# A change to a kernel

A Trainium2 kernel in Tile. Each change is traced through the code before it is run; then its result is given, and at the end why.

## The inputs

From the reference program:

~~~python
D_MODEL = 1024
BATCH = 1
SEQ = 512
DEPTH = 1
CHUNK = 64
Q_BLOCK = 128
HEAD_DIM = 64
H_DIFF = 4
H_FOX = 6
H_CHUNK = 6
N_PREV_CHUNKS = 8
REL_CLIP = 128
D_FF = 2816
CONV_WIDTH = 3
PLE_DIM = 256
EPS = 1e-6
NEG_INF = -1e30
W_DIFF = H_DIFF * HEAD_DIM
W_FOX = H_FOX * HEAD_DIM
W_CHUNK = H_CHUNK * HEAD_DIM
MIX_WIDTH = W_DIFF + W_FOX + W_CHUNK
IN_SIZES = (W_DIFF,) * 5 + (W_FOX,) * 3 + (H_FOX,) + (W_CHUNK,) * 3
IN_COLS = sum(IN_SIZES)
IN_SPLITS = tuple(int(c) for c in np.cumsum(IN_SIZES)[:-1])
ALIBI_SLOPES = tuple(2.0 ** (-8.0 * (h + 1) / H_DIFF) for h in range(H_DIFF))
kernel_name = "hymba_style_chunk_causal_hybrid_block"
_drawn_inputs = setup_inputs
def setup_inputs(seed: int = 0) -> dict:
    key = jax.random.key(seed)
    ks = jax.random.split(key, 20)
    f32 = jnp.float32
    nrm = lambda k, shape, s: jax.random.normal(k, shape, f32) * s
    gain = lambda k, shape: 1.0 + 0.05 * jax.random.normal(k, shape, f32)
    return {
        "x": jax.random.normal(ks[0], (BATCH, SEQ, D_MODEL), f32),
        "p": jax.random.normal(ks[1], (DEPTH, BATCH, SEQ, PLE_DIM), f32),
        "ln_mix": gain(ks[2], (DEPTH, D_MODEL)),
        "w_in": nrm(ks[3], (DEPTH, D_MODEL, IN_COLS), D_MODEL ** -0.5),
        "qk_gain": gain(ks[4], (DEPTH, 6, HEAD_DIM)),
        "lam_params": nrm(ks[5], (DEPTH, 4, HEAD_DIM), 0.1),
        "subln_gain": gain(ks[6], (DEPTH, HEAD_DIM)),
        "fgate_bias": jax.random.uniform(ks[7], (DEPTH, H_FOX), f32, 1.0, 4.0),
        "rel_bias": nrm(ks[8], (DEPTH, H_CHUNK, 2 * REL_CLIP + 1), 0.1),
        "w_out": nrm(ks[9], (DEPTH, MIX_WIDTH, D_MODEL), MIX_WIDTH ** -0.5),
        "ln_ffn": gain(ks[10], (DEPTH, D_MODEL)),
        "w_up": nrm(ks[11], (DEPTH, D_MODEL, 2 * D_FF), D_MODEL ** -0.5),
        "conv_w": nrm(ks[12], (DEPTH, CONV_WIDTH, 2 * D_FF), CONV_WIDTH ** -0.5),
        "conv_b": nrm(ks[13], (DEPTH, 2 * D_FF), 0.02),
        "w_down": nrm(ks[14], (DEPTH, D_FF, D_MODEL), D_FF ** -0.5),
        "ln_ple": gain(ks[15], (DEPTH, D_MODEL)),
        "w_ple_gate": nrm(ks[16], (DEPTH, D_MODEL, D_MODEL), D_MODEL ** -0.5),
        "w_ple_proj": nrm(ks[17], (DEPTH, PLE_DIM, D_MODEL), PLE_DIM ** -0.5),
    }
def setup_inputs(seed=0):
    import zlib
    import numpy as np
    out = dict(_drawn_inputs(seed))
    spreads = {}
    factors = {'subln_gain': 2.674, 'rel_bias': 8.0, 'conv_b': 4.475, 'ln_ple': 21.549}
    for name, (base, spread) in spreads.items():
        noise = np.random.default_rng([zlib.crc32(name.encode()), seed]).standard_normal(out[name].shape)
        drawn = base * np.exp(spread * noise) if base else spread * noise
        out[name] = __import__('jax').numpy.asarray(drawn.astype(out[name].dtype))
    for name, factor in factors.items():
        out[name] = (out[name] * factor).astype(out[name].dtype)
    return out
~~~

## The kernel

This version passes the check below.

~~~python
from contextlib import ExitStack
import concourse.bass as bass
import concourse.tile as tile
from concourse import mybir
from concourse.masks import make_identity
from concourse._compat import with_exitstack
F32 = mybir.dt.float32
F32R = mybir.dt.float32r
BF16 = mybir.dt.bfloat16
AF = mybir.ActivationFunctionType
ALU = mybir.AluOpType
AX = mybir.AxisListType
P = 128
D = 1024
S = 512
NT = S // P
KD = D // P
HD = 64
FF = 2816
NF = FF // P
PLE = 256
EPS = 1e-6
NEG = -1e30
CLIP = 128
NREL = 2 * CLIP + 1
LAM0 = 0.2
SLOPES = [2.0 ** (-8.0 * (h + 1) / 4) for h in range(4)]
IN_COLS = 3590
@with_exitstack
def kernel_body(ctx: ExitStack, tc: tile.TileContext, x, p, ln_mix, w_in, qk_gain,
                             lam_params, subln_gain, fgate_bias, rel_bias, w_out, ln_ffn, w_up,
                             conv_w, conv_b, w_down, ln_ple, w_ple_gate, w_ple_proj, out):
    nc = tc.nc
    x = x[0]
    p = p[0, 0]
    out = out[0]
    w_in, w_out, w_up, w_down = w_in[0], w_out[0], w_up[0], w_down[0]
    w_ple_gate, w_ple_proj = w_ple_gate[0], w_ple_proj[0]
    def f32(ap):
        return ap.bitcast(F32)
    cp = ctx.enter_context(tc.tile_pool(name="cp", bufs=1))
    dp = ctx.enter_context(tc.tile_pool(name="dp", bufs=1, space=bass.MemoryType.DRAM))
    ps = ctx.enter_context(tc.tile_pool(name="ps", bufs=1, space=bass.MemoryType.PSUM))
    class PE:
        pinned = False
        def matmul(self, *a, **k):
            ins = nc.tensor.matmul(*a, **k)
            if self.pinned:
                tc.keep_in_program_order(ins)
        def transpose(self, *a, **k):
            ins = nc.tensor.transpose(*a, **k)
            if self.pinned:
                tc.keep_in_program_order(ins)
    pe = PE()
    def bank(tag, name):
        return ps.tile([P, 512], F32, tag=tag, bufs={"z": 2, "s": 2, "t": 3, "o": 1}[tag], name=name)
    h = cp.tile([P, NT, D], F32, tag="h", name="h")
    Th = [cp.tile([P, 4, S], F32R, tag=f"Th{g}", name=f"Th{g}") for g in range(2)]
    Tl = [cp.tile([P, 4, S], F32R, tag=f"Tl{g}", name=f"Tl{g}") for g in range(2)]
    ident = cp.tile([P, P], F32, tag="ident", name="ident")
    make_identity(nc, ident)
    nhalf = cp.tile([P, 8], F32, tag="nhalf", name="nhalf")
    nc.vector.memset(nhalf, -0.5)
    onec = cp.tile([P, 1], F32, tag="onec", name="onec")
    nc.vector.memset(onec, 1.0)
    rstd = cp.tile([P, NT, 4], F32, tag="rstd", name="rstd")
    WARM = 6
    cols0 = cp.tile([P, 104], F32, tag="cols0", name="cols0")
    cols1 = cp.tile([P, 96], F32, tag="cols1", name="cols1")
    def load_gain(pool, tag, rtag, bufs, vec, name):
        g = pool.tile([P, D], F32, tag=tag, bufs=bufs, name=name)
        row = pool.tile([1, D], F32, tag=rtag, bufs=bufs, name=name + "_row")
        nc.sync.dma_start(out=row, in_=vec.unsqueeze(0))
        nc.gpsimd.partition_broadcast(g, row)
        return g
    pi = ctx.enter_context(tc.tile_pool(name="pi", bufs=1))
    W = {"pool": pi, "n": 768, "raw": 4, "hi": 8, "lo": 8}
    def load_w(src_fn, nk, m, n, name, eng=nc.vector, gain=None, later=False):
        wp, we = W["pool"], W["n"]
        raw = wp.tile([P, we], F32, tag="wraw", bufs=W["raw"], name=f"{name}_r")
        for dst, src in src_fn(raw):
            nc.sync.dma_start(out=dst, in_=src)
        hi = wp.tile([P, we], F32R, tag="whi", bufs=W["hi"], name=f"{name}_h")
        lo = wp.tile([P, we], F32R, tag="wlo", bufs=W["lo"], name=f"{name}_l")
        hv, lv = (t[:, : nk * n].rearrange("p (k c) -> p k c", k=nk) for t in (hi, lo))
        rv = raw[:, : nk * m].rearrange("p (k c) -> p k c", k=nk)
        if later:
            def split():
                nc.scalar.copy(hv[:, :, :m], rv)
                eng.tensor_tensor(out=lv[:, :, :m], in0=rv, in1=f32(hv[:, :, :m]), op=ALU.subtract)
                return hv, lv
            return split
        if gain is not None and eng is nc.gpsimd:
            for k in range(nk):
                eng.tensor_scalar(rv[:, k], rv[:, k], gain[:, k : k + 1], 1.0, ALU.mult, ALU.mult)
        if gain is None or eng is nc.gpsimd:
            nc.scalar.copy(hv[:, :, :m], rv)
            eng.tensor_tensor(out=lv[:, :, :m], in0=rv, in1=f32(hv[:, :, :m]), op=ALU.subtract)
        else:
            for k in range(nk):
                hk, lk, rk = (v[:, k, :m] for v in (hv, lv, rv))
                nc.scalar.activation(hk, rk, AF.Copy, scale=gain[:, k : k + 1])
                nc.vector.scalar_tensor_tensor(lk, rk, gain[:, k : k + 1], f32(hk), ALU.mult, ALU.subtract)
        return hv, lv
    def load_rect(w, k0, nk, c0, ncol, name, eng=nc.vector, gain=None):
        rows = w[k0 * P : (k0 + nk) * P, c0 : c0 + ncol].rearrange("(k p) c -> p k c", p=P)
        return load_w(lambda raw: [(raw[:, : nk * ncol].rearrange("p (k c) -> p k c", k=nk), rows)],
                      nk, ncol, ncol, name, eng, gain)
    def mm3(acc, ah, al, bh, bl, first, last):
        pe.matmul(acc, ah, bh, start=first, stop=False)
        pe.matmul(acc, ah, bl, start=False, stop=False)
        pe.matmul(acc, al, bh, start=False, stop=last)
    def token_stats(t, src, junk):
        r = rstd[:, t, :]
        nc.scalar.activation(junk, src, AF.Square, accum_out=r[:, 0:1])
        nc.gpsimd.tensor_scalar(r[:, 1:2], r[:, 0:1], 1.0 / D, EPS, ALU.mult, ALU.add)
        nc.gpsimd.tensor_tensor(out=r[:, 2:3], in0=r[:, 1:2], in1=nhalf[:, 0:1], op=ALU.pow)
        nc.gpsimd.tensor_scalar(r[:, 3:4], r[:, 2:3], r[:, 2:3], 1.0 / HD, ALU.mult, ALU.mult)
    def split_cols(src, t, g, name, gain=None):
        pt = bank("t", f"{name}_t{t}_{g}")
        for k in range(4):
            pe.transpose(pt[:, k * P : (k + 1) * P], src[:, k * P : (k + 1) * P], ident)
        v = pt.rearrange("p (k c) -> p k c", k=4)
        dh = Th[g][:, :, t * P : (t + 1) * P]
        dl = Tl[g][:, :, t * P : (t + 1) * P]
        if gain is None:
            nc.scalar.copy(dh, v)
            nc.vector.tensor_tensor(out=dl, in0=v, in1=f32(dh), op=ALU.subtract)
            return
        gk = [gain[:, 4 * g + k : 4 * g + k + 1] for k in range(4)]
        for k in range(4):
            nc.scalar.activation(dh[:, k], v[:, k], AF.Copy, scale=gk[k])
        for k in range(4):
            nc.vector.scalar_tensor_tensor(dl[:, k], v[:, k], gk[k], f32(dh[:, k]), ALU.mult, ALU.subtract)
    def tcol(T, k, t):
        return T[k // 4][:, k % 4, t * P : (t + 1) * P]
    p1 = tc.tile_pool(name="p1", bufs=1, side="right")
    ap = p1.__enter__()
    oall = ap.tile([P, 6, S], F32, tag="oall", name="oall")
    def in_w(c0, stride, ngrp, extra, name, pool_kk=()):
        n = ngrp * P + extra
        m = ngrp * P
        res = []
        for kk in range(KD // 2):
            def fn(raw, kk=kk):
                v = raw[:, : 2 * m].rearrange("p (k g c) -> p k g c", k=2, g=ngrp)
                return [(v[:, k], bass.AP(w_in.tensor, w_in.offset + (2 * kk + k) * P * IN_COLS + c0,
                                          [[IN_COLS, P], [stride, ngrp], [1, P]])) for k in range(2)]
            def load(later=False, kk=kk, fn=fn):
                if later:
                    return load_w(fn, 2, m, n, f"{name}_{kk}", nc.vector, None, True)
                hi, lo = load_w(fn, 2, m, n, f"{name}_{kk}", nc.gpsimd if kk in pool_kk else nc.vector)
                if extra:
                    src = wfg[:, 2 * kk : 2 * kk + 2, :]
                    nc.scalar.copy(hi[:, :, m:n], src)
                    nc.vector.tensor_tensor(out=lo[:, :, m:n], in0=src, in1=f32(hi[:, :, m:n]), op=ALU.subtract)
                return hi, lo
            res.append(load)
        return res, n
    def load_x(t, c=slice(0, D)):
        nc.sync.dma_start(out=h[:, t, c], in_=x[t * P : (t + 1) * P, c])
    gmix = cp.tile([P, KD], F32, tag="gmix", name="gmix")
    gmix_r = oall[0:KD, 2, NREL : NREL + P]
    nc.scalar.dma_start(out=gmix_r, in_=ln_mix[0].rearrange("(k p) -> k p", p=P))
    nc.scalar.preload_act_table_set("natural_log_exp_and_others")
    first_w, _ = in_w(0, 512, 3, 0, "A0")
    load_x(0, slice(0, S))
    first_w = [first_w[0](True), load_x(0, slice(S, D)), *(w(True) for w in first_w[1:])]
    del first_w[1]
    for t in range(1, NT):
        load_x(t)
    pe.pinned = True
    wm = bank("t", "warm")
    for _ in range(WARM):
        pe.transpose(wm[:, 0:P], ident, ident)
    pe.transpose(wm[:, P : P + KD], gmix_r, ident[0:KD, 0:KD])
    nc.scalar.copy(gmix, wm[:, P : P + KD])
    def first_norm(t):
        for g in range(2):
            split_cols(h[:, t, g * S : (g + 1) * S], t, g, "n1", gmix)
            yield
        token_stats(t, h[:, t, :], ap.tile([P, D], BF16, tag="e3", bufs=2, name=f"n1_sq{t}"))
    with tc.manual_schedule(engines={mybir.EngineType.Activation, mybir.EngineType.DVE}):
        n0 = first_norm(0)
        next(n0)
        ws0 = [first_w[0]()]
        for _ in range(WARM):
            pe.transpose(wm[:, 0:P], ident, ident)
        next(n0)
        ws0 += [w() for w in first_w[1:]]
        for _ in n0:
            pass
    first_w = ws0
    rows0 = ap.tile([P, P], F32, tag="e0", bufs=2, name="rows0")
    rows1 = ap.tile([P, P], F32, tag="e0", bufs=2, name="rows1")
    nc.vector.memset(rows0, 0.0)
    nc.vector.memset(rows1, 0.0)
    tc.keep_in_program_order(nc.gpsimd.dma_start(out=rows0[0:6, :].rearrange("r (j c) -> r j c", j=2),
                        in_=bass.AP(qk_gain.tensor, qk_gain.offset, [[HD, 6], [0, 2], [1, HD]])))
    tc.keep_in_program_order(nc.gpsimd.dma_start(out=rows0[6:7, :].rearrange("r (j c) -> r j c", j=2),
                        in_=bass.AP(subln_gain.tensor, subln_gain.offset, [[HD, 1], [0, 2], [1, HD]])))
    tc.keep_in_program_order(nc.gpsimd.dma_start(out=rows0[8:96, :], in_=conv_w[0, 0:2].rearrange("w (f p) -> (w f) p", p=P)))
    tc.keep_in_program_order(nc.gpsimd.dma_start(out=rows0[96:104, :], in_=ln_ple[0].rearrange("(k p) -> k p", p=P)))
    tc.keep_in_program_order(nc.gpsimd.dma_start(out=rows1[8:52, :], in_=conv_w[0, 2].rearrange("(f p) -> f p", p=P)))
    tc.keep_in_program_order(nc.gpsimd.dma_start(out=rows1[52:96, :], in_=conv_b[0].rearrange("(f p) -> f p", p=P)))
    fgb = ap.tile([P, 6], F32, tag="fgb", name="fgb")
    tc.keep_in_program_order(nc.gpsimd.dma_start(out=fgb, in_=bass.AP(fgate_bias.tensor, fgate_bias.offset, [[0, P], [1, 6]])))
    lam_t = ap.tile([P, 4, HD], F32, tag="e1", bufs=2, name="lam_t")
    tc.keep_in_program_order(nc.gpsimd.dma_start(out=lam_t, in_=bass.AP(lam_params.tensor, lam_params.offset, [[0, P], [HD, 4], [1, HD]])))
    relt = oall[0:6, 2, 0:NREL]
    tc.keep_in_program_order(nc.gpsimd.dma_start(out=relt, in_=rel_bias[0]))
    gq = cp.tile([P, 8], F32, tag="gq", name="gq")
    def columns():
        pc = bank("t", "pc")
        pe.transpose(pc[:, 0:P], rows0, ident)
        pe.transpose(pc[:, P : 2 * P], rows1, ident)
        nc.vector.tensor_copy(cols0, pc[:, 0:104])
        nc.vector.tensor_copy(cols1, pc[:, P : P + 96])
        nc.gpsimd.tensor_scalar(gq[:, 0:6], cols0[:, 0:6], HD ** -0.5, 1.0, ALU.mult, ALU.mult)
        nc.gpsimd.tensor_scalar(gq[:, 6:7], cols0[:, 6:7], 1.0 - LAM0, 1.0, ALU.mult, ALU.mult)
        yield
    lam_p = ap.tile([P, 2, HD], F32, tag="e0", bufs=2, name="lam_p")
    nc.vector.tensor_tensor(out=lam_p[:, 0, :], in0=lam_t[:, 0, :], in1=lam_t[:, 1, :], op=ALU.mult)
    nc.vector.tensor_tensor(out=lam_p[:, 1, :], in0=lam_t[:, 2, :], in1=lam_t[:, 3, :], op=ALU.mult)
    lam_s = ap.tile([P, 4], F32, tag="lams", name="lam_s")
    nc.vector.tensor_reduce(out=lam_s[:, 0:2], in_=lam_p, axis=AX.X, op=ALU.add)
    nc.scalar.activation(lam_s[:, 2:4], lam_s[:, 0:2], AF.Exp)
    nlam = ap.tile([P, 1], F32, tag="nlam", name="nlam")
    nc.vector.tensor_tensor(out=nlam, in0=lam_s[:, 3:4], in1=lam_s[:, 2:3], op=ALU.subtract)
    nc.gpsimd.tensor_scalar(nlam, nlam, -LAM0, 1.0, ALU.add, ALU.mult)
    EU = 640
    rel_x = dp.tile([6, P, 640], F32, tag="rel_x", name="rel_x")
    def rel_tables():
        ec = ap.tile([6, EU - NREL], F32, tag="e2", bufs=2, name="ec")
        nc.vector.memset(ec, 0.0)
        nc.vector.tensor_scalar(ec, ec, relt[:, NREL - 1 : NREL], 1.0, ALU.add, ALU.mult)
        er = ap.tile([6, NREL], F32, tag="e2", bufs=2, name="er")
        rev = bass.AP(relt.tensor, relt.offset + NREL - 1, [relt.ap[0], [-1, NREL]])
        nc.vector.tensor_copy(er, rev)
        rel_d = dp.tile([6, EU], F32, tag="rel_d", name="rel_d")
        tc.keep_in_program_order(nc.scalar.dma_start(out=rel_d[:, : EU - NREL], in_=ec))
        tc.keep_in_program_order(nc.scalar.dma_start(out=rel_d[:, EU - NREL :], in_=er))
        tc.keep_in_program_order(nc.scalar.dma_start(out=rel_x, in_=bass.AP(rel_d.tensor, rel_d.offset, [[EU, 6], [0, P], [1, EU]])))
        yield
    dist = oall[:, 5, :]
    tc.keep_in_program_order(
        nc.gpsimd.iota(dist, [[-1, S]], base=384, channel_multiplier=1, allow_small_or_imprecise_dtypes=True))
    nc.vector.scalar_tensor_tensor(dist, dist, -1.0, dist, ALU.mult, ALU.max)
    bones = oall[:, 4, 0:P]
    nc.gpsimd.memset(bones, 0.0)
    nc.gpsimd.memset(bones[0:HD, 0:HD], 1.0)
    nc.gpsimd.memset(bones[HD:P, HD:P], 1.0)
    wfg = ap.tile([P, KD, 6], F32, tag="wfg", name="wfg")
    tc.keep_in_program_order(nc.gpsimd.dma_start(out=wfg, in_=w_in[:, 2432:2438].rearrange("(k p) c -> p k c", p=P)))
    fg = oall[:, 3, :].rearrange("p (t c) -> p t c", t=NT)
    nc.vector.memset(fg, 0.0)
    def qk_zn(z, zn, t, name):
        sq = ap.tile([P, 2 * P], F32, tag="sq", bufs=1, name=f"{name}_sq{t}")
        nc.scalar.activation(sq, z[:, 0 : 2 * P], AF.Square)
        rs = ap.tile([P, 8], F32, tag="rs", bufs=3, name=f"{name}_rs{t}")
        nc.vector.tensor_reduce(out=rs[:, 0:4], in_=sq.rearrange("p (g c) -> p g c", c=HD), axis=AX.X, op=ALU.add)
        nc.gpsimd.tensor_scalar(rs[:, 0:4], rs[:, 0:4], rstd[:, t, 3:4], EPS, ALU.mult, ALU.add)
        nc.gpsimd.tensor_tensor(out=rs[:, 4:8], in0=rs[:, 0:4], in1=nhalf[:, 0:4], op=ALU.pow)
        nc.vector.scalar_tensor_tensor(zn[:, t, :].rearrange("p (g c) -> p g c", c=HD),
                                       z[:, 0 : 2 * P].rearrange("p (g c) -> p g c", c=HD), rstd[:, t, 2:3],
                                       rs[:, 4:8].unsqueeze(2).broadcast_to([P, 4, HD]), ALU.mult, ALU.mult)
    def feature_cols(zn, j, name):
        pt = bank("t", f"{name}_p")
        for t in range(NT):
            pe.transpose(pt[:, t * P : (t + 1) * P], zn[:, t, j * P : (j + 1) * P], ident)
        return pt
    UP, DN = slice(0, HD), slice(HD, P)
    HALF = (UP, DN)
    KL = [[ap.tile([P, S], F32R, tag=f"kl{b}{i}", name=f"kl{b}{i}") for i in range(2)] for b in range(2)]
    KL_FREE = list(KL)
    def key_zeros():
        for b in range(2):
            for i in range(2):
                c = HALF[1 - i]
                tc.keep_in_program_order(nc.gpsimd.tensor_scalar(
                    KL[b][i][c, :], onec[c, :].broadcast_to([HD, S]), 0.0, 1.0, ALU.mult, ALU.mult))
        yield
    def move(dst, src):
        nc.gpsimd.tensor_scalar(dst, f32(src), 1.0, 1.0, ALU.mult, ALU.mult)
    def split_q(zn, g, name):
        pt = feature_cols(zn, 0, name)
        q0, q1 = (ap.tile([P, S], F32R, tag="q", bufs=4, name=f"{name}_q{i}") for i in range(2))
        lo = ap.tile([P, S], F32R, tag="ql", bufs=1, name=f"{name}_ql")
        nc.scalar.activation(q0, pt, AF.Identity, scale=g)
        nc.vector.scalar_tensor_tensor(lo, pt, g, f32(q0), ALU.mult, ALU.subtract)
        move(q1[DN], q0[DN])
        move(q0[DN], lo[UP])
        move(q1[UP], lo[DN])
        return q0, q1
    def split_k(zn, g, name):
        pt = feature_cols(zn, 1, name)
        k0, k1 = (ap.tile([P, S], F32R, tag="k", bufs=4, name=f"{name}_k{i}") for i in range(2))
        kl = KL_FREE.pop(0)
        nc.scalar.activation(k0, pt, AF.Identity, scale=g)
        for hh in range(2):
            c = HALF[hh]
            nc.vector.scalar_tensor_tensor(kl[hh][c, :], pt[c, :], g[c, :], f32(k0[c, :]), ALU.mult, ALU.subtract)
        move(k1[DN], k0[DN])
        move(k1[UP], k0[DN])
        move(k0[DN], k0[UP])
        return (k0, k1), kl
    GAIN = {"A": 0, "B": 2, "C": 4}
    V, QK, ZN = {}, {}, {}
    def project(ws, n, t, z, evac, prefetch):
        for k in range(KD):
            wh, wl = ws[k // 2]
            mm3(z[:, :n], tcol(Th, k, t), tcol(Tl, k, t), wh[:, k % 2, :], wl[:, k % 2, :], k == 0, k == KD - 1)
            if k < KD - 1:
                yield
        evac()
        for w in prefetch:
            w()
        yield
    def in_unit(pr, part, n, t, ws, prefetch):
        name = f"{pr}{'b' if part else ''}"
        if t == 0:
            ZN[pr, part] = ap.tile([P, NT, 2 * P], F32, tag="zn", bufs=2, name=f"{name}_zn")
            if part == 0:
                V[pr] = ap.tile([P, NT, 2 * P], F32R, tag="V", bufs=3, name=f"{pr}_V")
        z = bank("s" if pr == "A0" and t % 2 else "z", f"{name}_z{t}")
        def evac():
            if part == 0:
                v = V[pr]
                vh = bass.AP(v.tensor, v[:, t, :].offset, [v.ap[0], [192, 2], [1, HD]])
                zv = z[:, 2 * P : 3 * P].rearrange("p (g c) -> p g c", c=HD)
                nc.scalar.activation(vh, zv, AF.Copy, scale=rstd[:, t, 2:3])
                nc.vector.scalar_tensor_tensor(v[:, t, HD : HD + P].rearrange("p (g c) -> p g c", c=HD), zv,
                                               rstd[:, t, 2:3], f32(vh), ALU.mult, ALU.subtract)
            elif n > 2 * P:
                nc.vector.scalar_tensor_tensor(fg[:, t, 0:6], z[:, 2 * P : 2 * P + 6], rstd[:, t, 2:3], fgb,
                                               ALU.mult, ALU.add)
            qk_zn(z, ZN[pr, part], t, name)
        return project(ws, n, t, z, evac, prefetch)
    def qk_cols(pr, part):
        g = GAIN[pr[0]]
        zn = ZN[pr, part]
        q = split_q(zn, gq[:, g : g + 1], f"{pr}_q{part}")
        yield
        QK[pr, part] = (q, *split_k(zn, cols0[:, g + 1 : g + 2], f"{pr}_k{part}"))
        yield
    fk_d = dp.tile([6, S], F32, tag="fk_d", name="fk_d")
    fq = ap.tile([P, NT, 8], F32, tag="fq", name="fq")
    def forget_cumsum():
        xv = fg[:, :, 0:6]
        fa = ap.tile([P, NT, 6], F32, tag="fa", name="fa")
        nc.vector.scalar_tensor_tensor(fa, xv, -1.0, xv, ALU.mult, ALU.max)
        nc.scalar.activation(fa, fa, AF.Exp, scale=-1.0)
        nc.scalar.activation(fa, fa, AF.Ln, bias=onec)
        nc.vector.scalar_tensor_tensor(xv, xv, 0.0, fa, ALU.min, ALU.subtract)
        yield
        pf = bank("t", "pf")
        for t in range(NT):
            pe.transpose(pf[:, t * P : (t + 1) * P], fg[:, t, :], ident)
        fs = ap.tile([P, S], F32, tag="bias", bufs=3, name="fs")
        ones = ap.tile([P, S], F32, tag="bias", bufs=3, name="f_ones")
        nc.gpsimd.memset(ones, 1.0)
        nc.vector.tensor_tensor_scan(fs, ones, pf, 0.0, ALU.mult, ALU.add)
        nf = ap.tile([6, S], F32, tag="bias", bufs=3, name="nf")
        nc.vector.tensor_scalar(nf, fs[0:6, :], -1.0, 1.0, ALU.mult, ALU.mult)
        nc.sync.dma_start(out=fk_d, in_=nf)
        yield
        pq = bank("t", "pq")
        for t in range(NT):
            pe.transpose(pq[:, t * P : (t + 1) * P], fs[:, t * P : (t + 1) * P], ident)
        nc.vector.tensor_copy(fq[:, :, 0:6], pq.rearrange("p (t c) -> p t c", t=NT)[:, :, 0:6])
        yield
    ptc = [ap.tile([P, S], F32R, tag=f"ptc{b}", name=f"ptc{b}") for b in range(2)]
    for b in range(2):
        nc.scalar.activation(ptc[b][:, 0:P], ident, AF.Copy, scale=0.0)
    def head_bias(kind, hd):
        tb = ap.tile([P, S], F32, tag="bias", bufs=3, name=f"bias_{kind}{hd}")
        if kind == "A":
            nc.gpsimd.tensor_scalar(tb, dist, -SLOPES[hd], 1.0, ALU.mult, ALU.mult)
        elif kind == "C":
            src = bass.AP(rel_x.tensor, rel_x[hd].offset + P - 1, [[EU - 1, P], [1, S]])
            nc.sync.dma_start(out=tb, in_=src)
        else:
            nc.sync.dma_start(out=tb, in_=bass.AP(fk_d.tensor, fk_d[hd : hd + 1, :].offset, [[0, P], [1, S]]))
        if kind != "B":
            nc.gpsimd.memset(tb[0:HD, S - HD : S], NEG)
            return lambda qb: [(0, tb[:, S - (qb + 1) * P : S])]
        dg = ap.tile([P, S], F32, tag="fbias", bufs=2, name=f"dg_{hd}")
        nc.gpsimd.affine_select(dg.rearrange("p (b c) -> p b c", b=NT), tb.rearrange("p (b c) -> p b c", b=NT),
                                pattern=[[0, NT], [-1, P]], compare_op=ALU.is_ge, fill=NEG, base=0,
                                channel_multiplier=1)
        return lambda qb: ([(0, tb[:, : qb * P])] if qb else []) + [(qb * P, dg[:, qb * P : (qb + 1) * P])]
    def softmax_map(m, hh, qb, bias, rowb, name):
        L = (qb + 1) * P
        N = max(L, 256)
        q, k, kl = m[0][hh], m[1][hh], m[2]
        c = slice(qb * P, L)
        sp = bank("s", f"{name}_s")
        pe.matmul(sp[:, :N], q[:, c], k[:, :N], start=True, stop=False)
        pe.matmul(sp[:, :N], q[:, c], kl[hh][:, :N], start=False, stop=True)
        e = ap.tile([P, L], F32, tag=f"e{qb}", bufs=2, name=f"{name}_e")
        st = ap.tile([P, 4], F32, tag="st", bufs=12, name=f"{name}_st")
        init = 3.0e38
        for n, (c0, tab) in enumerate(bias):
            c = slice(c0, c0 + tab.shape[1])
            acc = st[:, 3 * n : 3 * n + 1]
            nc.vector.tensor_tensor_reduce(out=e[:, c], in0=sp[:, c], in1=tab, scale=-1.0, scalar=init,
                                           op0=ALU.add, op1=ALU.min, accum_out=acc)
            init = acc
        if rowb is not None:
            nc.vector.scalar_tensor_tensor(st[:, 0:1], init, rowb, rowb, ALU.subtract, ALU.add)
            init = st[:, 0:1]
        nc.scalar.activation(e, e, AF.Exp, scale=-1.0, bias=init, accum_out=st[:, 1:2])
        nc.vector.reciprocal(st[:, 2:3], st[:, 1:2])
        return e, st
    BIAS, PROB, PT, O, PTC_OF = {}, {}, {}, {}, []
    def scores(pr, hh, qbs):
        kind, i = pr[0], int(pr[1])
        hd = 2 * i + hh
        if (pr, hh) not in BIAS:
            BIAS[pr, hh] = head_bias(kind, hd)
            PROB[pr, hh] = []
        for qb in qbs:
            bq = BIAS[pr, hh](qb)
            rowb = fq[:, qb, hd : hd + 1] if kind == "B" else None
            e, st = softmax_map(QK[pr, 0], hh, qb, bq, rowb, f"{pr}_{hh}_{qb}")
            if kind == "A":
                yield
                e2, st2 = softmax_map(QK[pr, 1], hh, qb, bq, rowb, f"{pr}_{hh}_{qb}b")
                nc.gpsimd.tensor_scalar(e2, e2, st2[:, 2:3], nlam, ALU.mult, ALU.mult)
                nc.vector.scalar_tensor_tensor(e, e, st[:, 2:3], e2, ALU.mult, ALU.add)
            else:
                nc.gpsimd.tensor_scalar(e, e, st[:, 2:3], 1.0, ALU.mult, ALU.mult)
            PROB[pr, hh].append(e)
            if hh == 1 and qb == NT - 1:
                KL_FREE.extend(QK[pr, part][2] for part in range(2) if (pr, part) in QK)
            yield
    def prob_cols(pr, hh):
        probs = PROB[pr, hh]
        tiles = []
        for kb in range(2):
            n = (NT - kb) * P
            pt = bank("t", f"{pr}_{hh}_pt{kb}")
            for qb in range(kb, NT):
                pe.transpose(pt[:, (qb - kb) * P : (qb - kb + 1) * P], probs[qb][:, kb * P : (kb + 1) * P], ident)
            th = ap.tile([P, S], F32R, tag="pth", bufs=3, name=f"{pr}_{hh}_pth{kb}")
            tl = ap.tile([P, S], F32R, tag="ptl", bufs=3, name=f"{pr}_{hh}_ptl{kb}")
            nc.scalar.copy(th[:, :n], pt[:, :n])
            nc.vector.tensor_tensor(out=tl[:, :n], in0=pt[:, :n], in1=f32(th[:, :n]), op=ALU.subtract)
            tiles.append((th[:, :n], tl[:, :n]))
            yield
        assert not PTC_OF
        PTC_OF.append((pr, hh))
        pt = bank("t", f"{pr}_{hh}_ptc")
        pe.transpose(pt[:, P : 2 * P], probs[3][:, 3 * P : 4 * P], ident)
        pe.transpose(pt[:, 2 * P : 3 * P], probs[2][:, 2 * P : 3 * P], ident)
        pe.transpose(pt[:, 3 * P : 4 * P], probs[3][:, 2 * P : 3 * P], ident)
        th, tl = ptc
        nc.scalar.copy(th[:, P:], pt[:, P:])
        nc.vector.tensor_tensor(out=tl[:, P:], in0=pt[:, P:], in1=f32(th[:, P:]), op=ALU.subtract)
        tiles.append((th[:, 2 * P :], tl[:, 2 * P :]))
        tiles.append((th[:, : 2 * P], tl[:, : 2 * P]))
        PT[pr, hh] = tiles
        yield
    def values(pr, hh):
        if hh == 0:
            O[pr] = oall[:, pairs.index(pr) % 6, :]
        base = hh * HD
        po = bank("o", f"{pr}_{hh}_po")
        for kb in range(NT):
            off = min(kb, 2) * P
            v = V[pr][:, kb, hh * P : (hh + 1) * P]
            for j in range(2):
                pe.matmul(po[:, off:], v, PT[pr, hh][kb][j], start=kb == 0 and j == 0, stop=kb == 3 and j == 1)
            if kb % 2 == 1 and kb < 3:
                yield
        PTC_OF.remove((pr, hh))
        other = HD - base
        tmp = ap.tile([P, S], F32, tag="otmp", bufs=1, name=f"{pr}_{hh}_ot")
        nc.scalar.copy(tmp[base : base + HD, :], po[other : other + HD, :])
        nc.vector.tensor_tensor(out=O[pr][base : base + HD, :], in0=po[base : base + HD, :],
                                in1=tmp[base : base + HD, :], op=ALU.add)
        yield
    def subln(pr):
        o = O[pr]
        sq = ap.tile([P, S], F32, tag="otmp", bufs=1, name=f"{pr}_osq")
        nc.scalar.activation(sq, o, AF.Square)
        pm = bank("o", f"{pr}_pm")
        pe.matmul(pm, bones, sq, start=True, stop=True)
        mt = ap.tile([P, S], F32, tag="fbias", bufs=2, name=f"{pr}_mt")
        nc.vector.tensor_scalar(mt, pm, 1.0 / HD, EPS, ALU.mult, ALU.add)
        y = ap.tile([P, S], F32, tag="fbias", bufs=2, name=f"{pr}_y")
        nc.scalar.activation(y, mt, AF.Ln)
        nc.scalar.activation(y, y, AF.Exp, scale=-0.5)
        nc.vector.tensor_tensor(out=sq, in0=y, in1=y, op=ALU.mult)
        nc.vector.scalar_tensor_tensor(sq, sq, -0.5, mt, ALU.mult, ALU.mult)
        nc.vector.scalar_tensor_tensor(y, sq, 1.5, y, ALU.add, ALU.mult)
        nc.vector.scalar_tensor_tensor(o, o, gq[:, 6:7], y, ALU.mult, ALU.mult)
        yield
    def split_o(k0, k1, c, eng=nc.vector):
        g, ks = k0 // 4, slice(k0 % 4, (k1 - 1) % 4 + 1)
        o = oall[:, k0 % 6 : (k1 - 1) % 6 + 1, c]
        nc.scalar.copy(Th[g][:, ks, c], o)
        eng.tensor_tensor(out=Tl[g][:, ks, c], in0=o, in1=f32(Th[g][:, ks, c]), op=ALU.subtract)
    def out_unit(n, t, ks, wts, prefetch):
        acc = bank("s" if n and ks[0] else "z", f"wo_{ks[0]}_{n}_{t}")
        for k in ks:
            mm3(acc, tcol(Th, k, t), tcol(Tl, k, t), wts[k][0][:, 0], wts[k][1][:, 0], k == ks[0], k == ks[-1])
            if k != ks[-1]:
                yield
        hv = h[:, t, n * S : (n + 1) * S]
        nc.vector.tensor_tensor(out=hv, in0=hv, in1=acc, op=ALU.add)
        for w in prefetch:
            w()
        yield
    pairs = ["A0", "A1", "B0", "B1", "B2", "C0", "C1", "C2"]
    parts = []
    for i in range(2):
        parts.append((f"A{i}", 0, i * P, 512, 3, 0))
        parts.append((f"A{i}", 1, 256 + i * P, 512, 2, 6 if i == 0 else 0))
    for i in range(3):
        parts.append((f"B{i}", 0, 1280 + i * P, 384, 3, 0))
    for i in range(3):
        parts.append((f"C{i}", 0, 2438 + i * P, 384, 3, 0))
    steps = {}
    def at(slot, gen, *args, start=1):
        steps.setdefault(slot, []).append((start, gen, args))
    def run(fill, todo):
        todo = [(start, gen(*args)) for start, gen, args in todo]
        for j in range(8):
            next(fill, None)
            while todo and j >= todo[0][0]:
                try:
                    next(todo[0][1])
                    break
                except StopIteration:
                    todo.pop(0)
        for _ in fill:
            pass
        for _, g in todo:
            for _ in g:
                pass
    T = {
        "n1": (0, 6), "n2": (0, 7), "n3": (2, 2), "col": (4, 1), "kz": (3, 5), "A0a": (6, 2), "A0b": (9, 0), "fc": (9, 2),
        "A1a": (15, 0), "A1b": (17, 3), "rel": (11, 0), "A0s01": (10, 1), "A0s02": (11, 1), "A0p0": (12, 5), "A0s11": (12, 5),
        "A0v0": (14, 6), "A0s12": (14, 1), "A0p1": (15, 4), "A0v1": (16, 3), "A0n": (17, 0), "A1s01": (18, 3), "A1s02": (18, 7),
        "A1p0": (20, 6), "A1s11": (20, 7), "A1v0": (21, 7), "A1s12": (21, 4), "A1p1": (23, 3), "A1v1": (24, 2), "A1n": (27, 2),
        "B0a": (22, 0), "B0s0": (24, 1), "B0s1": (24, 0), "B0p0": (25, 1), "B0v0": (26, 0), "B0p1": (26, 1), "B0v1": (27, 1),
        "B1a": (24, 4), "B1s0": (25, 4), "B1s1": (26, 3), "B1p0": (27, 1), "B1v0": (28, 1), "B1p1": (28, 3), "B1v1": (29, 1),
        "B2a": (28, 7), "B2s0": (29, 1), "B2s1": (30, 1), "B2p0": (31, 2), "B2v0": (32, 1), "B2p1": (32, 1), "B2v1": (33, 1),
        "C0a": (32, 5), "C0s0": (33, 5), "C0s1": (34, 4), "C0p0": (34, 4), "C0v0": (35, 7), "C0p1": (36, 1), "C0v1": (36, 6),
        "C1a": (36, 3), "C1s0": (37, 5), "C1s1": (38, 4), "C1p0": (38, 6), "C1v0": (40, 1), "C1p1": (40, 2), "C1v1": (41, 1),
        "C2a": (40, 5), "C2s0": (41, 2), "C2s1": (42, 1), "C2p0": (43, 1), "C2v0": (44, 1), "C2p1": (44, 2), "C2v1": (45, 4),
        "wA0b": (0, 0), "wA1a": (1, 0), "wA1b": (1, 0), "wB0a": (1, 0), "wB1a": (0, 0), "wB2a": (1, 0), "wC0a": (2, 0),
        "wC1a": (0, 0), "wC2a": (0, 0),
    }
    def add(key, gen, *args):
        at(T[key][0], gen, *args, start=T[key][1])
    POOL_KK = ((), (3,), (1, 3), (1, 2, 3), range(4))
    for t in range(1, NT):
        add(f"n{t}", first_norm, t)
    add("col", columns)
    add("kz", key_zeros)
    add("A0a", qk_cols, "A0", 0)
    add("A0b", qk_cols, "A0", 1)
    add("fc", forget_cumsum)
    add("A1a", qk_cols, "A1", 0)
    add("A1b", qk_cols, "A1", 1)
    add("rel", rel_tables)
    for pr in ("A0", "A1"):
        add(pr + "s01", scores, pr, 0, (0, 1))
        add(pr + "s02", scores, pr, 0, (2, 3))
        add(pr + "p0", prob_cols, pr, 0)
        add(pr + "v0", values, pr, 0)
        add(pr + "s11", scores, pr, 1, (0, 1))
        add(pr + "s12", scores, pr, 1, (2, 3))
        add(pr + "p1", prob_cols, pr, 1)
        add(pr + "v1", values, pr, 1)
        add(pr + "n", subln, pr)
    for pr in ("B0", "B1", "B2", "C0", "C1", "C2"):
        add(pr + "v1", values, pr, 1)
    for pr in ("B0", "B1", "B2", "C0", "C1", "C2"):
        add(pr + "a", qk_cols, pr, 0)
        add(pr + "s0", scores, pr, 0, range(NT))
        add(pr + "s1", scores, pr, 1, range(NT))
        add(pr + "p0", prob_cols, pr, 0)
        add(pr + "v0", values, pr, 0)
        add(pr + "p1", prob_cols, pr, 1)
    for k in steps:
        steps[k].sort(key=lambda x: x[0])
    pe.pinned = True
    wo = {}
    def WO(k, n):
        return nc.gpsimd if n == 1 or k >= 6 else nc.vector
    def wo_load(k, n):
        def load():
            wo[k, n] = load_rect(w_out, k, 1, n * S, S, f"wo{k}_{n}", WO(k, n))
        return load
    slot = 0
    ws = first_w
    for j, (pr, part, c0, stride, ngrp, extra) in enumerate(parts):
        n = ngrp * P + extra
        nxt = []
        if j + 1 < len(parts):
            q = parts[j + 1]
            loads, _ = in_w(q[2], q[3], q[4], q[5], f"{q[0]}{'b' if q[1] else ''}", POOL_KK[T["w" + q[0] + "ab"[q[1]]][0]])
            pre = [[lambda f=f: nxt.append(f())] for f in loads]
        else:
            pre = [[wo_load(k, 0) for k in ks] for ks in ((0, 1), (2, 3), (4,), (5,))]
        for t in range(NT):
            run(in_unit(pr, part, n, t, ws, pre[t]), steps.get(slot, []))
            slot += 1
            if slot >= 37:
                c = slice((slot - 37) * P, (slot - 36) * P)
                split_o(0, 4, c)
                if slot < 40:
                    split_o(4, 5, c)
        ws = nxt
    split_o(4, 5, slice(3 * P, S))
    split_o(5, 6, slice(0, S))
    for n in range(2):
        for t in range(NT):
            wts = {k: wo[k, n] for k in range(6)}
            pre = []
            if n == 0:
                pre = [wo_load(k, 1) for k in ((0, 1), (2, 3), (4,), (5,))[t]]
            else:
                pre = [wo_load(6 + t // 2, t % 2)]
            if slot == T["C1v1"][0] + 1:
                split_o(6, 7, slice(0, S))
            run(out_unit(n, t, range(6), wts, pre), steps.get(slot, []))
            slot += 1
    split_o(7, 8, slice(0, S))
    def last_out(t):
        for n in range(2):
            for _ in out_unit(n, t, (6, 7), {k: wo[k, n] for k in (6, 7)}, []):
                pass
    p1.__exit__(None, None, None)
    mp = ctx.enter_context(tc.tile_pool(name="mp", bufs=1, side="right", reuse_waits="tile"))
    def mtmp(dt, m, name):
        return mp.tile([P, S * m], dt, tag="conv", bufs=6, name=name)
    pproj = mp.tile([P, NT, D], F32, tag="pproj", name="pproj")
    g_ffn = load_gain(mp, "gain", "gainrow", 1, ln_ffn[0], "g_ffn")
    HN = {}
    def ffn_norm(t):
        token_stats(t, h[:, t, :], mtmp(BF16, 2, f"n2_sq{t}"))
        HN[t] = []
        for g in range(2):
            c = slice(g * S, (g + 1) * S)
            hn = mtmp(F32, 1, f"n2_hn{t}_{g}")
            nc.vector.scalar_tensor_tensor(hn, h[:, t, c], rstd[:, t, 2:3], g_ffn[:, c], ALU.mult, ALU.mult)
            HN[t].append(hn)
    def ffn_cols(t):
        for g in range(2):
            split_cols(HN[t][g], t, g, "n2")
    pT, WPP = [], {}
    def ple_cols():
        pin = mp.tile([P, NT, PLE], F32, tag="pin", name="pin")
        nc.sync.dma_start(out=pin, in_=p.rearrange("(t p) c -> p t c", p=P))
        for k in range(2):
            pt = bank("t", f"pT{k}")
            for t in range(NT):
                pe.transpose(pt[:, t * P : (t + 1) * P], pin[:, t, k * P : (k + 1) * P], ident)
            th = mp.tile([P, S], F32R, tag=f"pTh{k}", name=f"pTh{k}")
            tl = mp.tile([P, S], F32R, tag=f"pTl{k}", name=f"pTl{k}")
            nc.scalar.copy(th, pt)
            nc.vector.tensor_tensor(out=tl, in0=pt, in1=f32(th), op=ALU.subtract)
            pT.append((th, tl))
    def ple_load(n):
        WPP[n] = [load_rect(w_ple_proj, k, 1, n * S, S, f"wpp{k}_{n}", nc.gpsimd) for k in range(2)]
    def ple_unit(n, t):
        acc = bank("zs"[t % 2], f"pp_{n}_{t}")
        for k in range(2):
            a, b = (o[:, t * P : (t + 1) * P] for o in pT[k])
            mm3(acc, a, b, WPP[n][k][0][:, 0], WPP[n][k][1][:, 0], k == 0, k == 1)
        nc.scalar.copy(pproj[:, t, n * S : (n + 1) * S], acc)
    U, UW = {}, {}
    def load_up(f):
        eng = nc.gpsimd if f == 0 else nc.vector
        w6 = [load_rect(w_up, 0, 6, c * P, P, f"wu{c}", eng) for c in (f, NF + f)]
        def fn(raw):
            v = raw[:, : 4 * P].rearrange("p (g k c) -> p g k c", g=2, k=2)
            return [(v[:, g], w_up[6 * P : 8 * P, c * P : (c + 1) * P].rearrange("(k p) c -> p k c", p=P))
                    for g, c in enumerate((f, NF + f))]
        w2 = load_w(fn, 4, P, P, f"wu{f}_2")
        for g, c in enumerate((f, NF + f)):
            UW[c] = [tuple(w[:, k] for w in w6[g]) for k in range(6)] + [tuple(w[:, 2 * g + k] for w in w2) for k in range(2)]
    def up_part(f, c):
        if f not in UW:
            load_up(f)
        if f not in U:
            U[f] = bank("z" if f < NF else "s", f"u{f}")
        for k in range(KD):
            hi, lo = UW[f][k]
            mm3(U[f][:, c], hi, lo, Th[k // 4][:, k % 4, c], Tl[k // 4][:, k % 4, c], k == 0, k == KD - 1)
    def conv(f):
        u = U[f]
        c = mp.tile([P, S], F32, tag="conv", bufs=6, name=f"c{f}")
        nc.scalar.activation(c, u, AF.Identity, scale=cols1[:, 8 + f : 9 + f], bias=cols1[:, 52 + f : 53 + f])
        nc.vector.scalar_tensor_tensor(c[:, 1:], u[:, : S - 1], cols0[:, 52 + f : 53 + f], c[:, 1:], ALU.mult, ALU.add)
        nc.vector.scalar_tensor_tensor(c[:, 2:], u[:, : S - 2], cols0[:, 8 + f : 9 + f], c[:, 2:], ALU.mult, ALU.add)
        return c
    def ff_half(fs, a, n=2):
        c = slice(a * S // n, (a + 1) * S // n)
        for f in fs:
            up_part(f, c)
            yield
            up_part(NF + f, c)
            yield
    def ff_act(f):
        cg, cv = conv(f), conv(NF + f)
        nc.scalar.activation(cg, cg, AF.Silu)
        nc.vector.tensor_tensor(out=cg, in0=cg, in1=cv, op=ALU.mult)
        gh = mp.tile([P, S], F32R, tag="gh", bufs=12, name=f"gh{f}")
        gl = mp.tile([P, S], F32R, tag="gl", bufs=12, name=f"gl{f}")
        nc.scalar.copy(gh, cg)
        nc.vector.tensor_tensor(out=gl, in0=cg, in1=f32(gh), op=ALU.subtract)
        gT[f] = (gh, gl)
    def down(fs, n, after=None):
        tail = len(fs) - 4
        accs = [bank("t" if t < 3 else "o", f"dn_{fs[0]}_{n}_{t}") for t in range(NT)]
        wts = []
        def mm(i, t):
            a, b = (g[:, t * P : (t + 1) * P] for g in gT[fs[i]])
            mm3(accs[t], a, b, *wts[i], i == 0, i == len(fs) - 1)
        for i in range(0, len(fs), 2):
            for j in range(2):
                hi, lo = load_rect(w_down, fs[i + j], 1, n * S, S, f"wd{fs[i + j]}_{n}")
                wts.append((hi[:, 0], lo[:, 0]))
                for t in range(NT if i < tail else 0):
                    mm(i + j, t)
        for t in range(NT):
            for i in range(tail, len(fs)):
                mm(i, t)
            hv = h[:, t, n * S : (n + 1) * S]
            nc.vector.tensor_tensor(out=hv, in0=hv, in1=accs[t], op=ALU.add)
            if after is not None:
                after(t)
    gT = {}
    ple_cols()
    ple_load(0)
    last_out(0)
    ffn_norm(0)
    last_out(1)
    ffn_norm(1)
    last_out(2)
    ffn_norm(2)
    ffn_cols(0)
    last_out(3)
    ffn_norm(3)
    ffn_cols(1)
    for t in range(NT):
        ple_unit(0, t)
    for j, _ in enumerate(ff_half((0, 1), 0)):
        if j in (0, 2):
            ffn_cols(2 + j // 2)
    for _ in ff_half((0, 1), 1):
        pass
    pe.pinned = False
    for f in (0, 1):
        ff_act(f)
    ple_load(1)
    for t in range(NT):
        ple_unit(1, t)
    for f in range(2, 12):
        for _ in ff_half((f,), 0, 1):
            pass
        ff_act(f)
    for n in range(2):
        down(list(range(12)), n)
    for f in range(12, NF):
        for _ in ff_half((f,), 0, 1):
            pass
        ff_act(f)
    down(list(range(12, NF)), 0)
    def ple_norm(t):
        token_stats(t, h[:, t, :], mtmp(BF16, 2, f"n3_sq{t}"))
    def after(t):
        ple_norm(t)
        if t > 0:
            split_cols(h[:, t - 1, S:], t - 1, 1, "n3")
    for t in range(NT):
        split_cols(h[:, t, 0:S], t, 0, "n3")
    WG = []
    def gate_load(n):
        WG.append([])
        for k in range(KD):
            hi, lo = load_rect(w_ple_gate, k, 1, n * S, S, f"wg{k}_{n}", gain=cols0[:, 96 + k : 97 + k])
            WG[n].append((hi[:, 0], lo[:, 0]))
    down(list(range(12, NF)), 1, after)
    for n in range(2):
        gate_load(n)
        for t in range(NT):
            acc = bank("z", f"pg_{n}_{t}")
            for k in range(KD):
                mm3(acc, tcol(Th, k, t), tcol(Tl, k, t), *WG[n][k], k == 0, k == KD - 1)
            if n == 0 and t == 0:
                split_cols(h[:, 3, S:], 3, 1, "n3")
            y = mp.tile([P, S], F32, tag="conv", bufs=6, name=f"y{n}_{t}")
            c = slice(n * S, (n + 1) * S)
            nc.scalar.activation(y, acc, AF.Sigmoid, scale=rstd[:, t, 2:3])
            nc.vector.tensor_tensor(out=y, in0=y, in1=pproj[:, t, c], op=ALU.mult)
            nc.vector.tensor_tensor(out=y, in0=y, in1=h[:, t, c], op=ALU.add)
            nc.sync.dma_start(out=out[t * P : (t + 1) * P, c], in_=y)
_INS = ['x', 'p', 'ln_mix', 'w_in', 'qk_gain', 'lam_params', 'subln_gain', 'fgate_bias', 'rel_bias',
        'w_out', 'ln_ffn', 'w_up', 'conv_w', 'conv_b', 'w_down', 'ln_ple', 'w_ple_gate', 'w_ple_proj']
_OUTS = [((1, 512, 1024), 'float32')]
def kernel(**inputs):
    import numpy as _np
    import concourse.bacc as _bacc
    import concourse.tile as _tile
    from concourse import mybir as _mybir
    from concourse.bass_utils import run_bass_kernel_spmd as _run
    nc = _bacc.Bacc("TRN2", target_bir_lowering=False, num_devices=1)
    arrays, args = {}, []
    for name in _INS:
        a = _np.ascontiguousarray(inputs[name])
        arrays[f"in_{name}_dram"] = a
        args.append(nc.dram_tensor(f"in_{name}_dram", a.shape, _mybir.dt.from_np(a.dtype), kind="ExternalInput").ap())
    for i, (shape, dtype) in enumerate(_OUTS):
        dt = _mybir.dt.from_np(_np.dtype(dtype))
        args.append(nc.dram_tensor(f"out_{i}_dram", shape, dt, kind="ExternalOutput").ap())
    with _tile.TileContext(nc, schedule_with_timeline_sim=True) as tc:
        kernel_body(tc, *args)
    r = _run(nc, [arrays], core_ids=[0])
    got = tuple(r.results[0][f"out_{i}_dram"] for i in range(len(_OUTS)))
    return got[0]
~~~

## The check

Each version is built for the chip and then run in the instruction-level simulator with its race detector on. The run must end, and the outputs must be finite and agree with the reference within bounds. A version can fail by a data race, a semaphore race, a deadlock, NaN or inf, wrong values, a read of memory that it has not written, or a refusal by the build. The simulator fills memory that was never written with NaN and refuses most reads of bytes that still belong to an earlier tile. Tile gives a tile its slot at its first write; tiles of one tag take their slots in the order in which the code first writes them, while other ready work may be reordered; a deadlock over slots is found when the kernel is built.

## Change 1, to the kernel above

~~~diff
--- before.py
+++ after.py
@@ -175,21 +175,31 @@
         pe.transpose(wm[:, 0:P], ident, ident)
     pe.transpose(wm[:, P : P + KD], gmix_r, ident[0:KD, 0:KD])
     nc.scalar.copy(gmix, wm[:, P : P + KD])
+    UP, DN = slice(0, HD), slice(HD, P)
+    HALF = (UP, DN)
+    KL = [[ap.tile([P, S], F32R, tag=f"kl{b}{i}", name=f"kl{b}{i}") for i in range(2)] for b in range(2)]
+    KL_FREE = list(KL)
+    for b in range(2):
+        for i in range(2):
+            c = HALF[1 - i]
+            tc.keep_in_program_order(nc.gpsimd.tensor_scalar(
+                KL[b][i][c, :], onec[c, :].broadcast_to([HD, S]), 0.0, 1.0, ALU.mult, ALU.mult))
     def first_norm(t):
         for g in range(2):
             split_cols(h[:, t, g * S : (g + 1) * S], t, g, "n1", gmix)
             yield
         token_stats(t, h[:, t, :], ap.tile([P, D], BF16, tag="e3", bufs=2, name=f"n1_sq{t}"))
-    with tc.manual_schedule(engines={mybir.EngineType.Activation, mybir.EngineType.DVE}):
-        n0 = first_norm(0)
-        next(n0)
-        ws0 = [first_w[0]()]
-        for _ in range(WARM):
-            pe.transpose(wm[:, 0:P], ident, ident)
-        next(n0)
-        ws0 += [w() for w in first_w[1:]]
-        for _ in n0:
-            pass
+    given = tc.manual_schedule(engines={mybir.EngineType.Activation, mybir.EngineType.DVE, mybir.EngineType.Pool})
+    given.__enter__()
+    n0 = first_norm(0)
+    next(n0)
+    ws0 = [first_w[0]()]
+    for _ in range(WARM):
+        pe.transpose(wm[:, 0:P], ident, ident)
+    next(n0)
+    ws0 += [w() for w in first_w[1:]]
+    for _ in n0:
+        pass
     first_w = ws0
     rows0 = ap.tile([P, P], F32, tag="e0", bufs=2, name="rows0")
     rows1 = ap.tile([P, P], F32, tag="e0", bufs=2, name="rows1")
@@ -259,7 +269,7 @@
         nc.scalar.activation(sq, z[:, 0 : 2 * P], AF.Square)
         rs = ap.tile([P, 8], F32, tag="rs", bufs=3, name=f"{name}_rs{t}")
         nc.vector.tensor_reduce(out=rs[:, 0:4], in_=sq.rearrange("p (g c) -> p g c", c=HD), axis=AX.X, op=ALU.add)
-        nc.gpsimd.tensor_scalar(rs[:, 0:4], rs[:, 0:4], rstd[:, t, 3:4], EPS, ALU.mult, ALU.add)
+        nc.vector.tensor_scalar(rs[:, 0:4], rs[:, 0:4], rstd[:, t, 3:4], EPS, ALU.mult, ALU.add)
         nc.gpsimd.tensor_tensor(out=rs[:, 4:8], in0=rs[:, 0:4], in1=nhalf[:, 0:4], op=ALU.pow)
         nc.vector.scalar_tensor_tensor(zn[:, t, :].rearrange("p (g c) -> p g c", c=HD),
                                        z[:, 0 : 2 * P].rearrange("p (g c) -> p g c", c=HD), rstd[:, t, 2:3],
@@ -269,17 +279,6 @@
         for t in range(NT):
             pe.transpose(pt[:, t * P : (t + 1) * P], zn[:, t, j * P : (j + 1) * P], ident)
         return pt
-    UP, DN = slice(0, HD), slice(HD, P)
-    HALF = (UP, DN)
-    KL = [[ap.tile([P, S], F32R, tag=f"kl{b}{i}", name=f"kl{b}{i}") for i in range(2)] for b in range(2)]
-    KL_FREE = list(KL)
-    def key_zeros():
-        for b in range(2):
-            for i in range(2):
-                c = HALF[1 - i]
-                tc.keep_in_program_order(nc.gpsimd.tensor_scalar(
-                    KL[b][i][c, :], onec[c, :].broadcast_to([HD, S]), 0.0, 1.0, ALU.mult, ALU.mult))
-        yield
     def move(dst, src):
         nc.gpsimd.tensor_scalar(dst, f32(src), 1.0, 1.0, ALU.mult, ALU.mult)
     def split_q(zn, g, name):
@@ -540,7 +539,7 @@
             for _ in g:
                 pass
     T = {
-        "n1": (0, 6), "n2": (0, 7), "n3": (2, 2), "col": (4, 1), "kz": (3, 5), "A0a": (6, 2), "A0b": (9, 0), "fc": (9, 2),
+        "n1": (0, 6), "n2": (0, 7), "n3": (2, 2), "col": (4, 1), "A0a": (6, 2), "A0b": (9, 0), "fc": (9, 2),
         "A1a": (15, 0), "A1b": (17, 3), "rel": (11, 0), "A0s01": (10, 1), "A0s02": (11, 1), "A0p0": (12, 5), "A0s11": (12, 5),
         "A0v0": (14, 6), "A0s12": (14, 1), "A0p1": (15, 4), "A0v1": (16, 3), "A0n": (17, 0), "A1s01": (18, 3), "A1s02": (18, 7),
         "A1p0": (20, 6), "A1s11": (20, 7), "A1v0": (21, 7), "A1s12": (21, 4), "A1p1": (23, 3), "A1v1": (24, 2), "A1n": (27, 2),
@@ -559,7 +558,6 @@
     for t in range(1, NT):
         add(f"n{t}", first_norm, t)
     add("col", columns)
-    add("kz", key_zeros)
     add("A0a", qk_cols, "A0", 0)
     add("A0b", qk_cols, "A0", 1)
     add("fc", forget_cumsum)
@@ -609,6 +607,8 @@
         for t in range(NT):
             run(in_unit(pr, part, n, t, ws, pre[t]), steps.get(slot, []))
             slot += 1
+            if slot == 40:
+                given.__exit__(None, None, None)
             if slot >= 37:
                 c = slice((slot - 37) * P, (slot - 36) * P)
                 split_o(0, 4, c)
~~~

### Trace

1. The hunks in order.
- Hunk 1: the four `KL` tiles (tags `kl00`..`kl11`, `[128, 512]` F32R, pool `ap`) and their zeroing on GpSimd move from step `kz` to just after the `gmix` copy. The `with tc.manual_schedule` over Activation and DVE becomes `given`, adds Pool, and stays open.
- Hunk 2: the scale-plus-EPS of `rs[:, 0:4]` in `qk_zn` moves from GpSimd to VectorE.
- Hunk 3: the old `KL`, `UP`, `DN`, `HALF` and `key_zeros` definitions go.
- Hunks 4 and 5: `"kz"` leaves `T` and the `add` list.
- Hunk 6: `given.__exit__` runs when `slot == 40`.

2. Are the zero halves of `KL` written before they are read? The loop writes `KL[b][0][DN]` and `KL[b][1][UP]` from `onec * 0.0 * 1.0`. `onec` is set by `nc.vector.memset(onec, 1.0)` above. `split_k` writes `kl[hh][HALF[hh]]`, the other halves. The first read, `kl[hh][:, :N]` in `softmax_map`, is at slot 10. `UP`, `DN` and `HALF` are defined before every user. All four tiles are covered.

3. Space. `KL` has the same tags and size in the same pool `ap`, so the total is unchanged.

4. Is the VectorE operand set legal? In and out are `rs[:, 0:4]` fp32 in SBUF, the pointer scalar is `rstd[:, t, 3:4]` fp32 `[P,1]`, and the second scalar is immediate. All start at partition 0, so no quadrant mismatch arises. The instruction before it on DVE is the `tensor_reduce` that writes the same bytes. The Trainium skill, "VectorE: DVE Perf Modes", says a same-engine read-after-write needs a semaphore; Tile draws it from the `rs` tile dependency. The arithmetic is the same fp32 multiply and add.

5. Does `given` close once? `parts` has 4 + 3 + 3 = 10 entries with NT = 4, so `slot` runs 1..40 after the increment. `slot == 40` is met once, after the last unit and before `split_o(0, 4, c)` with `c = 384:512`.

6. The large change: ACT, DVE and Pool now run slots 0..39 in traced order, and PE is already pinned. Data dependencies always point backwards in traced order. A cycle therefore needs a tile whose first write waits for a slot released by a reader or writer traced later. Each rotating tag is checked below.

7. Is `rstd[:, t]` traced before use? Slot 0 has `n1` (0,6) and `n2` (0,7). At j=6 and j=7 `n1` takes its two yields; `token_stats(1)` and all of `n2` drain after the fill. `n3` (2,2) ends at j=4 of slot 2. `in_unit` t=1, 2, 3 evacuate in slots 1, 2, 3, later in each case.

8. Tag `e0`, bufs 2. `rows0` and `rows1` take both slots through `nc.vector.memset`. Next comes `lam_p = ap.tile([P, 2, HD], F32, tag="e0", bufs=2)`, first written by `nc.vector.tensor_tensor(out=lam_p[:, 0, :], ...)`. That line is traced in the setup code, before slot 0, now inside `given`. It is the third tile of the tag, so it needs `rows0` or `rows1` released. Their only readers are `pe.transpose(pc[:, 0:P], rows0, ident)` and the `rows1` twin in `columns()`, traced at `"col": (4, 1)`, slot 4.

9. Can those transposes run while DVE holds at `lam_p`? `pe.pinned = True`, so each PE instruction carries `keep_in_program_order`. The `pc` transposes follow the matmuls of slots 0..3 and the first k of slot 4. The chain, by hand:
- Slot 0: matmuls into `A0_z0` need `Th`, `Tl` of t=0 and `ws0`, all traced before `lam_p`. These can run.
- Slot 0, j=6: `split_cols` for t=1 transposes on PE, and `dl` is written by `nc.vector.scalar_tensor_tensor(dl[:, k], ...)`, traced after `lam_p`.
- Slot 1: `mm3` with `tcol(Tl, k, 1)` reads that `dl` in its third matmul, `pe.matmul(acc, al, bh, ...)`.
So PE stops in slot 1 on a DVE instruction that stands behind the `lam_p` write. The `lam_p` write waits for a free `e0` slot, which waits for PE in slot 4, which is behind slot 1. That is a closed cycle: `lam_p` write, then `dl` of t=1, then slot-1 matmul, then `pc` transpose, then release of `rows0`, then `lam_p` write.

10. Why did the passing version escape? Its `with` block ended before `rows0`. DVE work after that point could be reordered, so the `lam_p` write was deferred past slot 4, while the next `e0` tile, `A0_0_0_e` at slot 10, kept tag order. `nlam` is first needed at slot 10. With DVE held in traced order, that deferral is gone. The `lam_p` line is unchanged by the diff, and nothing else frees `e0` earlier.

11. Remaining tags, briefly.
- `e1`: `lam_t` is one tile; its readers are the `lam_p` writes, and the other slot is free.
- `e3`: `n1_sq0..3` are each written once by ACT and never read, so they release at once.
- `e2`: slot 11 sorts `rel` (11,0) before `A0s02` (11,1). `ec` and `er` are read by scalar DMAs traced before the `e2` score tiles.
- `zn`, bufs 2: the third tile, `A1`, is first written at the end of slot 8, after `A0a` at slot 6 read the first.
- Pool: the setup `dma_start` calls, `iota` and the `bones` memsets take no rotating slot except the `rows` and `lam_t` fills. The Pool op on `nlam` waits on the `lam_p` chain, so Pool also stalls, ahead of `token_stats(1)`, which adds a second arm to the cycle.
None of these comes before the cycle of step 9.

12. Weighing. The `KL` move and the engine change close cleanly in steps 2 to 4. The slot cycle on `e0` follows from printed lines on every schedule that keeps DVE in traced order, and a deadlock over slots is found when the kernel is built, before any value or race is tested. The open point is how strictly `manual_schedule` holds order against a slot wait. The forecast is a deadlock, reported at build.

Verdict before the run: it deadlocks (chance of passing: 14 in 100).

### Result

The version deadlocked.

~~~text
DeadlockException: Deadlock detected!
Tile A1_0_r_527 (needed by I-528, InstDMACopy from kernel.py::82) is waiting for a slot of tag 'wraw' of pool 'pi' (bufs=4); all of that tag's slots are held by A0b_0_r_268, A0b_1_r_360, A0b_2_r_434, A0b_3_r_477.
Tile n1_t2_1_308 (needed by I-309, InstMatmult from kernel.py::51) is waiting for a slot of tag 't' of pool 'ps' (bufs=3); all of that tag's slots are held by n1_t1_0_243, n1_t1_1_277, n1_t2_0_295.
Tile lam_p_195 (needed by I-196, InstTensorTensor from kernel.py::233) is waiting for a slot of tag 'e0' of pool 'p1' (bufs=2); all of that tag's slots are held by rows0_179, rows1_180.
If the tiles on a line above must be live at the same time, raise bufs= for their tag or give some of them another tag.
  line 822, in kernel: with _tile.TileContext(nc, schedule_with_timeline_sim=True) as tc:
~~~

## Trying a fix

Steps 8 and 9 found it: I-196 writes `lam_p_195` while `rows0_179` and `rows1_180` hold `e0`'s two slots; the other lines follow. Tag `e1` has a spare slot. `wo_load(4, 0)` at slot 38 repeats the slip, awaiting weights read at slot 39; it moves there.

~~~diff
--- before.py
+++ after.py
@@ -230,5 +230,5 @@
         nc.gpsimd.tensor_scalar(gq[:, 6:7], cols0[:, 6:7], 1.0 - LAM0, 1.0, ALU.mult, ALU.mult)
         yield
-    lam_p = ap.tile([P, 2, HD], F32, tag="e0", bufs=2, name="lam_p")
+    lam_p = ap.tile([P, 2, HD], F32, tag="e1", bufs=2, name="lam_p")
     nc.vector.tensor_tensor(out=lam_p[:, 0, :], in0=lam_t[:, 0, :], in1=lam_t[:, 1, :], op=ALU.mult)
     nc.vector.tensor_tensor(out=lam_p[:, 1, :], in0=lam_t[:, 2, :], in1=lam_t[:, 3, :], op=ALU.mult)
@@ -604,5 +604,5 @@
             pre = [[lambda f=f: nxt.append(f())] for f in loads]
         else:
-            pre = [[wo_load(k, 0) for k in ks] for ks in ((0, 1), (2, 3), (4,), (5,))]
+            pre = [[wo_load(k, 0) for k in ks] for ks in ((0, 1), (2, 3), (), (4, 5))]
         for t in range(NT):
             run(in_unit(pr, part, n, t, ws, pre[t]), steps.get(slot, []))
~~~

`lam_p` takes the second `e1` slot beside `lam_t`, with no added space; both are released before slot 10. Loading `wo4` after slot 39's matmuls keeps its ACT copy from blocking the slot-38 exponentials that `C1p0` needs. At slot 24 the `V` write of `B2` precedes `A1v1` in the trace, but PE reaches those reads without later ACT work. The remaining risk is another hidden slot wait while the three engines hold traced order. Chance of passing: 82 in 100.

The patched version passed the check.

The run confirms that the patched version builds, with `given` still spanning the setup and slots 0 to 39, and gives right values; it was not run on a chip. The patch cures the fault. The slot wait of `wo_load(4, 0)` was derived from the code: no message showed it, and neither hunk ran alone, so the need for the second is not proven. The reason given for that hunk is false: `C1p0` reads the probabilities of `C1s0`, whose exponentials are traced in slot 37, before the copy of `wo4`. After that copy PE has only the last scores of `C1s1`, the transposes of `C1p0` and the first two k of slot 39 before the needed slot is free. None of these needs ACT or DVE work behind the copy, so by the printed lines this wait closes no cycle and does not repeat the fault of `lam_p`.

## Why change 1 failed

The rule comes from the check and the message: a tile beyond its tag's `bufs` gets a slot only when an earlier tile's reads and writes are done, so on an engine held to traced order those reads and writes must not depend on work that stands behind the waiting write. Before the change the `with` block closed ahead of `rows0`, and DVE could defer the `lam_p` write past the `pc` transposes.

On a chip. The build stops while the instructions are being ordered, so no program exists and nothing reaches a chip.

The trace in hindsight. Steps 8 and 9 decided it. Step 9 counts one k of slot 4 ahead of the `pc` transposes where `"col": (4, 1)` puts two. It is also false in "So PE stops in slot 1": the message has PE waiting in slot 0, for the bank of `n1_t2_1`, with the three `t` banks held by `n1_t1_0`, `n1_t1_1` and `n1_t2_0`, whose DVE readers stand behind the same `lam_p` write. Step 12 left open how strictly `manual_schedule` holds order; the result bears out that DVE keeps it against a slot wait. Step 11 noted the free `e1` slot that the patched version uses, but its list leaves out `V`, the PSUM tags and the weight tags, among others, so step 6 is false in "Each rotating tag is checked below". The Pool stall that step 11 names was a consequence: the patched version keeps Pool in order and leaves the `nlam` line in place.

To carry over. When a change widens a fixed-order region over more of an engine's instructions, take each rotating tag with a tile first written inside it, count its tiles against `bufs`, and check that the readers which free the needed slot are traced before that write, or at least can run without any work that the held order keeps behind it.
